# A change to a kernel

A Trainium2 kernel in Tile. Each change is traced through the code before it is run; then its result is given, and at the end why.

## The inputs

From the reference program:

~~~python
D_MODEL = 1024
BATCH = 1
SEQ = 1024
DEPTH = 2
CHUNK = 64
HG_HEADS = 4
HG_DK = 128
HG_W = HG_HEADS * HG_DK
RET_HEADS = 4
RET_DK = 128
RET_DV = 256
RET_QK = RET_HEADS * RET_DK
RET_V = RET_HEADS * RET_DV
ML_HEADS = 4
ML_DK = 128
ML_DV = 256
ML_QK = ML_HEADS * ML_DK
ML_V = ML_HEADS * ML_DV
CONV_W = 4
D_FF = 4 * D_MODEL
EPS = 1e-6
GATE_CAP = 15.0
ROPE_BASE = 10000.0
N_EVEN = (DEPTH + 1) // 2
N_ODD = DEPTH // 2
EVEN_IN = 4 * HG_W + 2 * RET_QK + 2 * RET_V
EVEN_OUT = HG_W + RET_V
ODD_IN = 2 * ML_QK + 2 * ML_V + 2 * ML_HEADS
kernel_name = 'hybrid_hgrn2_retnet_mlstm'
_drawn_inputs = setup_inputs
def setup_inputs(seed: int = 0) -> dict:
    key = jax.random.key(seed)
    ks = jax.random.split(key, 16)
    f32 = jnp.float32
    def nrm(k, shape, fan_in):
        return jax.random.normal(k, shape, f32) * fan_in ** -0.5
    x = jax.random.normal(ks[0], (BATCH, SEQ, D_MODEL), f32)
    norm_g = 1.0 + 0.05 * jax.random.normal(ks[1], (DEPTH, 4, D_MODEL), f32)
    hg_lower_bound = 0.5 * jax.random.normal(ks[2], (DEPTH + 1, HG_W), f32)
    ev_w_in = nrm(ks[3], (N_EVEN, D_MODEL, EVEN_IN), D_MODEL)
    ev_hg_norm_g = 1.0 + 0.05 * jax.random.normal(ks[4], (N_EVEN, HG_DK), f32)
    ev_ret_norm_g = 1.0 + 0.05 * jax.random.normal(ks[5], (N_EVEN, RET_DV), f32)
    ev_w_out = nrm(ks[6], (N_EVEN, EVEN_OUT, D_MODEL), EVEN_OUT)
    od_w_in = nrm(ks[7], (N_ODD, D_MODEL, ODD_IN), D_MODEL)
    od_conv_w = nrm(ks[8], (N_ODD, CONV_W, 2 * ML_QK), CONV_W)
    od_conv_b = 0.02 * jax.random.normal(ks[9], (N_ODD, 2 * ML_QK), f32)
    kg1, kg2 = jax.random.split(ks[10])
    i_bias = 0.1 * jax.random.normal(kg1, (N_ODD, ML_HEADS), f32)
    f_bias = jnp.linspace(3.0, 6.0, ML_HEADS, dtype=f32)[None, :] + 0.1 * jax.random.normal(kg2, (N_ODD, ML_HEADS), f32)
    od_gate_b = jnp.stack([i_bias, f_bias], axis=1)
    od_ml_norm_g = 1.0 + 0.05 * jax.random.normal(ks[11], (N_ODD, ML_DV), f32)
    od_w_out = nrm(ks[12], (N_ODD, ML_V, D_MODEL), ML_V)
    mlp_w1 = nrm(ks[13], (DEPTH, D_MODEL, D_FF), D_MODEL)
    mlp_w2 = nrm(ks[14], (DEPTH, D_FF, D_MODEL), D_FF)
    return {'x': x, 'norm_g': norm_g, 'hg_lower_bound': hg_lower_bound,
            'ev_w_in': ev_w_in, 'ev_hg_norm_g': ev_hg_norm_g, 'ev_ret_norm_g': ev_ret_norm_g,
            'ev_w_out': ev_w_out, 'od_w_in': od_w_in, 'od_conv_w': od_conv_w, 'od_conv_b': od_conv_b,
            'od_gate_b': od_gate_b, 'od_ml_norm_g': od_ml_norm_g, 'od_w_out': od_w_out,
            'mlp_w1': mlp_w1, 'mlp_w2': mlp_w2}
def setup_inputs(seed=0):
    import zlib
    import numpy as np
    out = dict(_drawn_inputs(seed))
    spreads = {}
    factors = {'hg_lower_bound': 3.128, 'od_conv_b': 8.0}
    for name, (base, spread) in spreads.items():
        noise = np.random.default_rng([zlib.crc32(name.encode()), seed]).standard_normal(out[name].shape)
        drawn = base * np.exp(spread * noise) if base else spread * noise
        out[name] = __import__('jax').numpy.asarray(drawn.astype(out[name].dtype))
    for name, factor in factors.items():
        out[name] = (out[name] * factor).astype(out[name].dtype)
    return out
~~~

## The kernel

This version passes the check below. Parts that the changes do not touch are left out, as marked.

~~~python
from contextlib import ExitStack, contextmanager
import concourse.bass as bass
import concourse.tile as tile
from concourse import mybir
from concourse._compat import with_exitstack
F32 = mybir.dt.float32
F32R = mybir.dt.float32r
BF16 = mybir.dt.bfloat16
U8 = mybir.dt.uint8
AF = mybir.ActivationFunctionType
ALU = mybir.AluOpType
PSUM = bass.MemoryType.PSUM
P = 128
SEQ = 1024
D = 1024
NH = 4
HALF = 512
NT = HALF // P
NK = D // P
EPS = 1e-6
GATE_CAP = 15.0
DK_SCALE = 128.0 ** -0.5
ROOT = D ** -0.5
LEVELS = (1, 2, 4, 8, 16, 32, 64)
GAMMA = [1.0 - 2.0 ** (-5.0 - h) for h in range(NH)]
PV_GPRE = 0
PV_LB = 32
PV_HG = 44
PV_RET = 45
PV_ML = 47
PV_CW = 49
PV_CB = 81
PV_N = 89
CS_ID = 0
CS_QD = 128
CS_QDR = 132
CS_KD = 136
CS_N = 140
EV_JOBS = ("ph0", "gh0", "pr0", "gr0", "ph1", "pr1", "gr1", "ph2", "gh2", "ph3", "pr2", "gr2", "pr3", "gr3")
EV_K = (0, 4, 5, 1, 6, 7, 2, 3, 8, 9, 10, 11)
OD_JOBS = ("p0", "g0", "p1", "g1", "p2", "g2", "p3", "g3")
UE = 2 * 8 + 4 * 6 + 12
UO = 2 * 4 + 4 * 4 + 8
class Home:
    def tile(self, *args, **kwargs):
        return self.pool.tile(*args, **kwargs)
class Homes:
    def __init__(self, named, tags, other):
        self.named, self.tags, self.other = named, tags, other
    def tile(self, *args, **kwargs):
        home = self.named if kwargs.get("tag") in self.tags else self.other
        return home.tile(*args, **kwargs)
@with_exitstack
def hybrid_kernel(ctx, tc, x, norm_g, pv_d, cs_d, mk_d, dec_d, cos_d, sin_d, wg_d, gb_d, w_ev, w_od, w_mlp, out):
    nc = tc.nc
    cp = ctx.enter_context(tc.tile_pool(name="cp", bufs=1))
    wp = ctx.enter_context(tc.tile_pool(name="wp", bufs=3))
    sm = ctx.enter_context(tc.tile_pool(name="sm", bufs=4))
    kt, rl, rr, pj, ms, ml, m8, mr, mg, my, mh, pl, pr = (Home() for _ in range(13))
    XT = ("z0", "z1", "x2", "x3")
    rg = Homes(rl, {*XT, "tmp", "a0", "a1", "a2", "a3"}, rr)
    live = {}
    def open_pool(home, name, side, bufs=1, **kind):
        live[name] = tc.tile_pool(name=name, bufs=bufs, side=side, reuse_waits="tile", **kind)
        home.pool = live[name].__enter__()
    def close(*names):
        for n in names:
            live.pop(n).__exit__(None, None, None)
    def open_left(with_kt=True):
        open_pool(rl, "rl", "left")
        if with_kt:
            open_pool(kt, "kt", "left", 28)
    def open_ms():
        open_pool(ms, "ms", "left", 4, space=PSUM)
    def open_right():
        open_pool(rr, "rr", "right")
        open_pool(pj, "pj", "right", 4, space=PSUM)
    def pieces(tags, name, shape=(512,), dtype=F32):
        return [rg.tile([P, *shape], dtype, tag=z, name=f"{name}{z}") for z in tags]
    def joined(tag, name, dtype=F32):
        t = rg.tile([P, 2, HALF], dtype, tag=tag, name=name)
        return t[:, 0], t[:, 1]
    def bank(pool, name):
        return pool.tile([P, 512], F32, tag="bank", name=name)
    pv = cp.tile([P, PV_N], F32, name="pv")
    cs = cp.tile([P, CS_N], F32, name="cs")
    ident = cs[:, CS_ID:CS_ID + P]
    nhalf = cp.tile([P, 1], F32, name="nhalf")
    nc.vector.memset(nhalf, -0.5)
    xs = [[tc.dram_tile([NT, P, D], F32, name=f"xs{s}_{j}") for j in range(2)] for s in range(3)]
    def x_src(s, t):
        return x[t * P:(t + 1) * P, :] if s == 0 else xs[s - 1][t // NT][t % NT]
    def x_dst(s, t):
        return out[t * P:(t + 1) * P, :] if s == 3 else xs[s][t // NT][t % NT]
    def rsq(dst, mean, plus=EPS):
        nc.gpsimd.tensor_scalar(out=dst, in0=mean, scalar1=plus, scalar2=None, op0=ALU.add)
        nc.gpsimd.tensor_tensor(out=dst, in0=dst, in1=nhalf, op=ALU.pow)
    def mean_sq(x, root, acc, junk=None):
        if junk is None:
            junk = sm.tile([P, 512], BF16, tag="junk", bufs=1, name="junk")[:, :x.shape[-1]]
        nc.scalar.activation(out=junk, in_=x, func=AF.Square, scale=root, accum_out=acc)
    def scratch(name):
        t = rg.tile([P, 512], F32, tag="tmp", bufs=2, name=name)
        return t, t.bitcast(BF16)
    raws = []
    MLP_UNITS = [0, 2, 4, 3, 5, 0, 1, 2, 3, 4, 5, *range(6, 60), 60, 63, 61, 62, 60, 63, 61, 62]
    RING = (0, 2, 4)
    kept = {}
    def mixer_raws(w, jobs, n):
        first, second, u = [], [], 0
        for job in jobs:
            m = 4 if job[0] == "g" else 2
# ... lines 113 to 115 left out
            if m == 4:
                kept[n, job] = [[tc.dram_tile([P, 1024], F32, name=f"kw{n}_{job}_{o}{z}") for z in "hl"] for o in range(7)]
                mine = [(F32R, z) for o in RING for z in kept[n, job][o]]
            second += mine
        last = [w[i] for i in range(u, n)]
        return first + last + second + last
    raws += mixer_raws(w_ev, EV_JOBS, UE)
    raws += [w_mlp[u] for u in MLP_UNITS]
    raws += mixer_raws(w_od, OD_JOBS, UO)
    raws += [w_mlp[64 + u] for u in MLP_UNITS]
    NRAW = 4
    loaded, count = [], {"taken": 0, "freed": 0, "given": 0}
    def pump():
        while len(loaded) < min(count["freed"] + NRAW, len(raws)):
            i = len(loaded)
            dtype, src = raws[i] if isinstance(raws[i], tuple) else (F32, raws[i])
            raw = wp.tile([P, 1024], dtype, tag="raw", bufs=NRAW, name=f"raw{i}")
            nc.sync.dma_start(out=raw if dtype == F32 else raw.bitcast(F32), in_=src)
            loaded.append(raw)
    def take_raw():
        pump()
        n = count["taken"]
        count["taken"] += 1
        return loaded[n]
    def free_raw(n=1):
        count["freed"] += n
        pump()
    def split_w(dst, src):
        hi, lo = dst
        nc.scalar.copy(out=hi, in_=src)
        nc.vector.tensor_tensor(out=lo, in0=src, in1=hi.bitcast(F32), op=ALU.subtract)
    def new_pair(i):
        return (wp.tile([P, 1024], F32R, tag="hi", name=f"whi{i}"),
                wp.tile([P, 1024], F32R, tag="lo", name=f"wlo{i}"))
    def std_prep(i):
        raw = take_raw()
        hl = new_pair(i)
        split_w(hl, raw)
        free_raw()
        return hl
    def operands(wide):
        if wide:
            a11, a21, a22, a12 = (take_raw() for _ in range(4))
            t = wp.tile([P, 1024], F32, tag="ws", bufs=1, name="ws")
        else:
# ... lines 161 to 163 left out
            t = wp.tile([P, 1024], F32, tag="ws", bufs=1, name="ws")[:, 0:512]
        def op(o, x0, x1, f):
            nc.vector.tensor_tensor(out=o, in0=x0, in1=x1, op=f)
# ... lines 167 to 182 left out
    def begun_operands():
        def op(o, x0, x1, f):
            nc.vector.tensor_tensor(out=o, in0=x0, in1=x1, op=f)
        def blocks():
            r1, r2 = take_raw(), take_raw()
            t = wp.tile([P, 1024], F32, tag="ws", bufs=1, name="ws")[:, 0:512]
            a11, a12, a21, a22 = r1[:, 0:512], r1[:, 512:1024], r2[:, 0:512], r2[:, 512:1024]
            op(t, a21, a22, ALU.add)
            return t, a11, a12, a21, a22
        for p in range(2):
            raw = take_raw()
            t = wp.tile([P, 1024], F32, tag="ws", bufs=1, name="ws")[:, 0:512]
# ... lines 195 to 210 left out
        def elements():
            if begun:
                yield from begun_operands()
            for p in range(begun, n):
                yield from operands(False)
        gen = elements()
        total = 7 * n - 2 * begun
        def prep(j):
            def run(i):
                hl = new_pair(i)
                for e in range(min(2, total - 2 * j)):
                    c = slice(e * 512, (e + 1) * 512)
                    split_w((hl[0][:, c], hl[1][:, c]), next(gen))
                if 2 * j + 2 >= total:
                    next(gen, None)
                return hl
            return run
# ... lines 228 to 231 left out
            def run(i):
                hl = new_pair(i)
                if o == 0:
                    gen.append(operands(True))
                split_w(hl, next(gen[0]))
                if o == 6:
                    next(gen[0], None)
                if keep:
                    for d, z in zip(keep[o], hl):
                        nc.sync.dma_start(out=d, in_=z.bitcast(F32))
                return hl
            return run
        return [prep(o) for o in range(7)]
    held = {}
    def kept_preps(keep):
        def prep(o):
            def run(i):
                if o in RING:
                    held[i] = 2
                    return take_raw(), take_raw()
                hl = new_pair(i)
                for d, z in zip(keep[o], hl):
                    nc.sync.dma_start(out=z.bitcast(F32), in_=d)
                return hl
            return run
        return [prep(o) for o in range(7)]
    def mixer_plan(jobs, n, outs):
        units = []
        for prep in (group_preps, kept_preps):
            for job in jobs:
                units += prep(kept[n, job]) if job[0] == "g" else pair_preps(1)
            units += [std_prep] * outs
        return units
    BEGUN = 3
    def mlp_plan():
        units = [std_prep] * BEGUN + pair_preps(16, BEGUN)
        for _ in range(7):
            units += group_preps()
        return units + [std_prep] * 8
    plan = mixer_plan(EV_JOBS, UE, 12) + mlp_plan() + mixer_plan(OD_JOBS, UO, 8) + mlp_plan()
    ready = []
    def take_first():
        for _ in range(2):
            ready.append(plan[len(ready)](len(ready)))
    def next_units(j):
        n = count["given"]
        count["given"] += j
        for i in [i for i in held if i < n]:
            free_raw(held.pop(i))
        while len(ready) < min(n + 3, len(plan)):
            ready.append(plan[len(ready)](len(ready)))
        return ready[n:n + j]
    def next_unit():
        return next_units(1)[0]
    def pair_product(hT, o, acc, hi, lo):
        first = o in (0, 1, 3)
        for k in range(4):
            c = slice(k * P, (k + 1) * P)
            h, l = hT[k][o]
            more = not first
            nc.tensor.matmul(acc, hi[:, c], h, start=first and k == 0, stop=False, skip_group_check=more)
            nc.tensor.matmul(acc, hi[:, c], l, start=False, stop=False, skip_group_check=more)
            nc.tensor.matmul(acc, lo[:, c], h, start=False, stop=k == 3, skip_group_check=more)
    def group_product(hT, o, acc, hi, lo):
        first = o in (0, 1, 3)
        for k, t in [(k, t) for k in range(4) for t in range(2)]:
            w = slice(k * 256, (k + 1) * 256)
            h, l = hT[k][o]
            c = slice(t * P, (t + 1) * P)
            a = acc[:, t]
            nc.tensor.matmul(a, h[:, c], hi[:, w], start=first and k == 0 and t == 0, stop=False, skip_group_check=True)
            nc.tensor.matmul(a, l[:, c], hi[:, w], start=False, stop=False, skip_group_check=True)
            nc.tensor.matmul(a, h[:, c], lo[:, w], start=False, stop=k == 3, skip_group_check=True)
    def add(o, x0, x1):
        nc.vector.tensor_tensor(out=o, in0=x0, in1=x1, op=ALU.add)
    def combine(product, acc, p1, p5, c11, c12, c21, c22, last=AF.Copy):
        X, Y, Z = acc
# ... lines 309 to 322 left out
    FIRST = (ms, ms, pj)
    L, R = slice(0, 256), slice(256, 512)
    def quads(c1, c2):
        return c1[:, L], c1[:, R], c2[:, L], c2[:, R]
    def accs(nm, pools):
        return [bank(z, nm + c) for z, c in zip(pools, "xyz")]
    def proj_pair(hT, nm, blocks, state=None, last=AF.Copy, pools=(pj, pj, pj)):
        state = {"e": 0} if state is None else state
        acc = [z[:, 0:256] for z in accs(nm, pools)]
        def product(o, a):
            e = state["e"]
            state["e"] += 1
            if e % 2 == 0:
                state["w"] = next_unit()
            c = slice((e % 2) * 512, (e % 2 + 1) * 512)
            pair_product(hT, o, a, *(z[:, c] for z in state["w"]))
        p1 = rg.tile([P, 512], F32, tag="p1", bufs=2, name=nm + "p")
        combine(product, acc, p1[:, 0:256], p1[:, 256:512], *blocks, last=last)
    def proj_group(hT, nm, blocks, pools=(pj, pj, pj)):
        acc = [z.rearrange("p (t n) -> p t n", t=2) for z in accs(nm, pools)]
        def part():
            return rg.tile([P, 2, 256], F32, tag="p1", bufs=2, name=nm + "p")
        def product(o, a):
            group_product(hT, o, a, *next_unit())
        combine(product, acc, part(), part(), *blocks)
    def proj_tok(kts, name, joint=1):
        pss = [bank(pj, f"{name}_{t}") for t in range(NT)]
        n = len(kts) // 2
        groups = [[u] for u in range(n - joint)] + [list(range(n - joint, n))]
        for us in groups:
            ws = next_units(len(us))
            for t in range(NT):
                c = slice(t * P, (t + 1) * P)
                for u, (hi, lo) in zip(us, ws):
                    for k in range(2):
                        h, l = kts[2 * u + k]
                        w = slice(k * 512, (k + 1) * 512)
                        nc.tensor.matmul(pss[t], h[:, c], hi[:, w], start=(u == 0 and k == 0), stop=False)
                        nc.tensor.matmul(pss[t], l[:, c], hi[:, w], start=False, stop=False)
                        nc.tensor.matmul(pss[t], h[:, c], lo[:, w], start=False, stop=(u == n - 1 and k == 1))
        return pss
    def split_scaled(ps, gain, name):
        hi = kt.tile([P, HALF], F32R, tag="kt", name=name + "h")
        nc.scalar.activation(out=hi, in_=ps, func=AF.Copy, scale=gain)
        lo = kt.tile([P, HALF], F32R, tag="kt", name=name + "l")
        nc.vector.scalar_tensor_tensor(out=lo, in0=ps, scalar=gain, in1=hi.bitcast(F32),
                                       op0=ALU.mult, op1=ALU.subtract)
        return hi, lo
    rstd = {}
    hTs = {}
    def right_sums(stage):
        b11, b12, t1, t2, b21, t3, b22, t4 = (z[:, c] for z in stage for c in (L, R))
        for o, x0, x1 in ((t1, b12, b11), (t2, b22, t1), (t3, b22, b12), (t4, b21, t2)):
            nc.vector.tensor_tensor(out=o, in0=x0, in1=x1, op=ALU.subtract)
    def right_split(stage, k, p11, tiles):
        def split(dst, src):
            nc.scalar.copy(out=dst[0], in_=src)
            nc.vector.tensor_tensor(out=dst[1], in0=src, in1=dst[0].bitcast(F32), op=ALU.subtract)
        c = slice((k % 2) * 256, (k % 2 + 1) * 256)
        ops = [tuple(z[:, c] for z in p11)]
        split(ops[0], stage[0][:, L])
        for j in range(3):
            pt = tiles(j)
            split(pt, stage[j + 1])
            ops += [tuple(y[:, c] for y in pt) for c in (L, R)]
        return ops
    def load_x(s, half):
        xn = []
        for t in range(NT):
            xt = rg.tile([P, D], F32, tag=f"x{t}", name=f"xn{s}_{half}_{t}")
            nc.sync.dma_start(out=xt, in_=x_src(s, half * NT + t))
            xn.append(xt)
        return xn
    def pre_norm(s, half, xn, staging):
        if s == 0 and half == 0:
            nc.sync.dma_start(out=cs, in_=cs_d)
            nc.sync.dma_start(out=pv, in_=pv_d)
            take_first()
        for t, xt in enumerate(xn):
            if s == 0:
                r = sm.tile([P, 1], F32, tag="rs", name=f"r0_{half}_{t}")
                mean_sq(xt, ROOT, r, scratch(f"j0_{half}_{t}")[1])
                rsq(r, r)
                nc.vector.tensor_scalar_mul(xt, xt, r)
            else:
                nc.scalar.activation(out=xt, in_=xt, func=AF.Copy, scale=rstd[half, t])
        hT = []
        def columns(k):
            return [[xt[:, (k + 4 * j) * P:(k + 4 * j + 1) * P] for xt in xn] for j in range(2)]
        def flip(k, cols):
            ps = bank(ms, f"tp{s}_{half}_{k}")
            for t in range(NT):
                nc.tensor.transpose(out=ps[:, t * P:(t + 1) * P], in_=cols[t], identity=ident)
            return ps, pv[:, PV_GPRE + s * 8 + k:PV_GPRE + s * 8 + k + 1]
        def pair_tile(nm):
            return tuple(kt.tile([P, HALF], F32R, tag="kt", name=f"bT{s}_{half}_{nm}{z}") for z in "hl")
        for k in range(4):
            stage = staging(f"xb{s}_{half}_{k}_", k)
            sa = stage[0]
            b11, b12, t1, t2, b21, t3, b22, t4 = (z[:, c] for z in stage for c in (L, R))
            cols = columns(k)
            ps, g = flip(k, cols[0])
            nc.scalar.activation(out=sa, in_=ps, func=AF.Copy, scale=g)
            ps, g = flip(k + 4, cols[1])
            nc.scalar.activation(out=b21, in_=ps[:, L], func=AF.Copy, scale=g)
            nc.scalar.activation(out=b22, in_=ps[:, R], func=AF.Copy, scale=g)
            right_sums(stage)
            if k % 2 == 0:
                p11 = pair_tile(f"a{k}")
            hT.append(right_split(stage, k, p11, lambda j: pair_tile(f"{'bcd'[j]}{k}")))
        hTs[s, half] = hT
    def load_grow(s):
        g = cp.tile([P, D], F32, tag="grow", name=f"grow{s}")
        row = norm_g[2 * s + 1:2 * s + 2, :]
        nc.sync.dma_start(out=g, in_=row.broadcast_to([P, D]))
        return g
    def post_sq(p, t, n, ss, dst, grow):
        mean_sq(p, ROOT, ss[t][:, n:n + 1])
        if n == 0:
            nc.gpsimd.tensor_scalar(out=ss[t][:, 0:1], in0=ss[t][:, 0:1], scalar1=EPS, scalar2=None, op0=ALU.add)
        nc.vector.tensor_tensor(out=dst, in0=p, in1=grow[:, n * 512:(n + 1) * 512], op=ALU.mult)
    def post_finish(s, half, t, y0, p1, ss, grow, tags=("z0", "z1")):
        y1, junk = scratch("ptmp")
        post_sq(p1, t, 1, ss, y1, grow)
        rs = sm.tile([P, 1], F32, tag="rs", name=f"rs{s}_{half}_{t}")
        rsq(rs, ss[t][:, 1:2], ss[t][:, 0:1])
        xt = rg.tile([P, D], F32, tag=tags[t % len(tags)], name=f"xr{s}_{half}_{t}")
# ... lines 450 to 454 left out
        r = cp.tile([P, 1], F32, tag=f"rstd{half}_{t}", name=f"r{s}_{half}_{t}")
# ... lines 456 to 459 left out
    def post_sums(s, half):
        return [sm.tile([P, 2], F32, tag=f"pss{t}", bufs=2, name=f"pss{s}_{half}_{t}") for t in range(NT)]
    def mixer_out(s, half, yT, nxt, y0_tags, stage_tags):
        grow = load_grow(s)
        ss = post_sums(s, half)
        xn = load_x(*nxt)
        p0 = proj_tok(yT, f"o{s}_{half}_0")
        y0 = pieces(y0_tags, f"y0_{s}_{half}")
        for t in range(NT):
            post_sq(p0[t], t, 0, ss, y0[t], grow)
        pre_norm(*nxt, xn, lambda nm, k: pieces(stage_tags[k % 2], nm))
        p1 = proj_tok(yT, f"o{s}_{half}_1")
        for t in range(NT):
            post_finish(s, half, t, y0[t], p1[t], ss, grow)
    def mixer_last(s, yT):
        grow = load_grow(s)
        ss = post_sums(s, 1)
        p0 = proj_tok(yT, f"o{s}_1_0")
        y0 = pieces(("a0", "a1", "a2", "a3"), f"y0_{s}_1")
        for t in range(NT):
            post_sq(p0[t], t, 0, ss, y0[t], grow)
# ... lines 481 to 484 left out
        for t in range(NT):
            xt = post_finish(s, 1, t, y0[t], p1[t], ss, grow, XT)
            parts = [kt.tile([P, HALF], F32, tag="kt", name=f"xk{s}_{t}_{n}") for n in range(2)]
# ... lines 488 to 493 left out
    def even_begin():
        ev_state["hg"] = rg.tile([P, NH, P], F32, tag="hgs", name="s_hg")
        ev_state["rt"] = rg.tile([P, NH, 256], F32, tag="st", name="s_rt")
        mk = rg.tile([P, 6, P], U8, name="mk")
        mkf = rg.tile([P, D], F32, tag="z0", name="mkf")
        nc.sync.dma_start(out=mkf[:, 0:6 * P], in_=mk_d)
        nc.vector.tensor_copy(out=mk, in_=mkf[:, 0:6 * P].rearrange("p (m t) -> p m t", m=6))
        ev_state["mk"] = mk
        dec = rg.tile([P, NH * P], F32, tag="dec", name="dec")
        nc.sync.dma_start(out=dec, in_=dec_d)
        ev_state["dec"] = dec
    lbt = cp.tile([P, 2, NH], F32, name="lbt")
    def make_lb():
        v = pv[:, PV_LB:PV_LB + 12].rearrange("p (r h) -> p r h", r=3)
        m = sm.tile([P, NH], F32, tag="lb", bufs=2, name="lbm")
        nc.vector.tensor_tensor(out=m, in0=v[:, 0], in1=v[:, 1], op=ALU.max)
        nc.vector.tensor_tensor(out=m, in0=m, in1=v[:, 2], op=ALU.max)
        e = cp.tile([P, 3, NH], F32, name="lbe")
# ... lines 512 to 514 left out
        t = sm.tile([P, NH], F32, tag="lb", bufs=2, name="lbs")
# ... lines 516 to 520 left out
    def transposed_split(y, c0, gain, name):
        ps = bank(ms, name + "p")
        for t in range(NT):
            nc.tensor.transpose(out=ps[:, t * P:(t + 1) * P], in_=y[t // 2][:, t % 2, c0:c0 + P], identity=ident)
        return split_scaled(ps, gain, name)
    gate_tiles = {}
    def gates_tile(half, h):
        if h % 2 == 0:
            gate_tiles["t"] = rg.tile([P, 4, 2, 256], F32, tag=f"y{h // 2}", name=f"gate{half}_{h}")
        t = gate_tiles["t"]
        return [t[:, 2 * (h % 2) + j] for j in range(2)]
    def silu_gate(c, nm, gain=1.0):
        for j in range(2):
            tmp = rg.tile([P, 2, 256], F32, tag="tmp", bufs=2, name=nm + f"sg{j}")
            nc.scalar.activation(out=tmp, in_=c[j], func=AF.Sigmoid)
            nc.vector.scalar_tensor_tensor(out=c[j], in0=c[j], scalar=gain, in1=tmp, op0=ALU.mult, op1=ALU.mult)
    def scan_states(home, nm):
        t = rg.tile([P, 257], F32, tag="sc", bufs=1, name=nm + "sc")[:, :home.shape[1]]
        return [home, t, home, t, home]
    def hg_chain(half, h, hT):
        nm = f"hg{half}_{h}"
        mk = ev_state["mk"]
        if h % 2 == 0:
            qp, ks = joined("x0", nm + "qk")
            tt, st = joined("x1", nm + "ts")
            ktm, = pieces(("a0",), nm + "kt")
        else:
            qp, ks, tt, st, ktm = pieces(("a1", "a2", "a3", "a4", "a5"), nm + "c")
        st = st.rearrange("p (c t) -> p c t", c=NT)
        proj_pair(hT, nm + "p", quads(tt, qp), pools=FIRST if h == 0 else (pj, pj, pj))
# ... lines 551 to 585 left out
        for m in LEVELS:
# ... lines 587 to 595 left out
            nc.vector.tensor_tensor(out=s_end, in0=s_end, in1=f_end, op=ALU.mult)
        ps = bank(ms, nm + "kt")
        for c in range(NT):
            nc.tensor.transpose(out=ps[:, c * P:(c + 1) * P], in_=ks[:, c * P:(c + 1) * P], identity=ident)
        nc.scalar.copy(out=ktm, in_=ps)
        return qp, tt, st, ktm
    def hg_values(half, h, hT):
        nm = f"hv{half}_{h}"
        v = pieces(("a6", "a7"), nm + "v", (2, 256))
        g = pieces((("a8", "a9"), ("a10", "a11"))[h // 2], nm + "g", (2, 256))
        proj_group(hT, nm, (*v, *g))
        silu_gate(g, nm)
        return v, g
    def hg_scan(half, h, chain, v, g):
        nm = f"hg{half}_{h}"
# ... lines 611 to 614 left out
        for c in range(NT):
            pb = bank(ms, nm + f"o{c}")
            o, u = pb[:, 0:P], pb[:, P:2 * P]
            ss = sm.tile([P, 1], F32, tag="hss", name=nm + f"ss{c}")
            rs = sm.tile([P, 1], F32, tag="hrs", name=nm + f"rs{c}")
# ... lines 620 to 637 left out
    def rope(c, cos, sin):
        tmp = rg.tile([P, HALF], F32, tag="tmp", bufs=2, name="rtmp")
        nc.vector.tensor_tensor(out=tmp[64:128], in0=c[0:64], in1=sin[0:64], op=ALU.mult)
        nc.vector.tensor_tensor(out=tmp[0:64], in0=c[64:128], in1=sin[64:128], op=ALU.mult)
        nc.vector.tensor_tensor(out=c, in0=c, in1=cos, op=ALU.mult)
        nc.vector.tensor_tensor(out=c, in0=c, in1=tmp, op=ALU.add)
    def rt_keys(half, h, hT, cos, sin):
        nm = f"rt{half}_{h}"
# ... lines 646 to 649 left out
        rope(rq, cos, sin)
        ps = bank(ms, nm + "kt")
        for c in range(NT):
            nc.tensor.transpose(out=ps[:, c * P:(c + 1) * P], in_=rk[:, c * P:(c + 1) * P], identity=ident)
# ... lines 654 to 662 left out
    def rt_values(half, h, hT):
        nm = f"rv{half}_{h}"
        v = pieces((("a12", "a13"), ("a14", "a15"))[h % 2], nm + "v", (2, 256))
        g = gates_tile(half, h)
        proj_group(hT, nm, (*v, *g))
        silu_gate(g, nm, cs[:, CS_QD + h:CS_QD + h + 1])
        return v, g
    def rt_scan(half, h, keys, v, g):
        nm = f"rt{half}_{h}"
# ... lines 672 to 674 left out
        for c in range(NT):
# ... lines 676 to 678 left out
            ss = sm.tile([P, 1], F32, tag="hss", name=nm + f"ss{c}")
            rs = sm.tile([P, 1], F32, tag="hrs", name=nm + f"rs{c}")
# ... lines 681 to 696 left out
    def even(half, nxt):
# ... lines 698 to 702 left out
        def flush():
            for kind, h, g in done:
                if kind == "h":
                    yT[h] = transposed_split(g, (h % 2) * P, pv[:, PV_HG:PV_HG + 1], f"hy{half}_{h}")
                else:
                    for j in range(2):
                        yT[4 + 2 * h + j] = transposed_split(g, j * P, pv[:, PV_RET + j:PV_RET + j + 1], f"ry{half}_{h}_{j}")
            done.clear()
# ... lines 711 to 731 left out
        if nxt:
            mixer_out(0, half, yT, nxt, ("a1", "a2", "a3", "a4"),
                      (("a0", "a5", "a6", "a7"), ("a12", "a13", "a14", "a15")))
        else:
            mixer_last(0, yT)
    ml_state = {}
    def odd_begin():
        s_ml = rg.tile([P, NH, 257], F32, tag="st", name="s_ml")
        tails = rg.tile([P, 8, 3], F32, name="tails")
        nc.vector.memset(tails, 0.0)
        wg, = pieces(("a7",), "wg")
        wg = wg[:, 0:64]
        nc.sync.dma_start(out=wg, in_=wg_d)
        gb = cp.tile([P, 8], F32, name="gb")
        nc.sync.dma_start(out=gb, in_=gb_d.broadcast_to([P, 8]))
        wh = cp.tile([P, 2, 64], F32R, name="wh")
# ... lines 748 to 750 left out
    def ml_gates(half, hT):
        hi, lo = ml_state["wg"]
        ps = bank(ms, f"gate{half}")
        for o, kh, n in ((0, 0, 0), (1, 0, 1), (0, 0, 1), (3, 1, 0), (5, 1, 1)):
            for k in range(4):
# ... lines 756 to 759 left out
                nc.tensor.matmul(a, hi[:, c], l, start=False, stop=False, skip_group_check=True)
                nc.tensor.matmul(a, lo[:, c], h, start=False, stop=kh == 1 and k == 3, skip_group_check=True)
        z, = pieces(("a7",), f"gz{half}")
        nc.scalar.copy(out=z[0:8], in_=ps[0:8])
        ps = bank(ms, f"gt{half}")
        for c in range(NT):
            nc.tensor.transpose(out=ps[:, c * 8:(c + 1) * 8], in_=z[0:8, c * P:(c + 1) * P], identity=ident[0:8, 0:8])
        g = rg.tile([P, NT, 8], F32, tag="gates", name=f"gates{half}")
# ... lines 768 to 774 left out
        nc.vector.reciprocal(out=f, in_=f)
        d1, = pieces(("a6",), f"dz{half}")
        nc.gpsimd.memset(d1, 0.0)
        return g, d1
    def conv_silu(xb, u, dst, scale, half):
        tails = ml_state["t"]
        nc.scalar.copy(out=xb[:, 0:3], in_=tails[:, u, :])
        nc.scalar.copy(out=tails[:, u, :], in_=xb[:, HALF:HALF + 3])
        w = [pv[:, PV_CW + u * 4 + j:PV_CW + u * 4 + j + 1] for j in range(4)]
        a = rg.tile([P, HALF], F32, tag="tmp", bufs=2, name=f"cacc{half}_{u}")
        nc.vector.tensor_scalar(out=a, in0=xb[:, 0:HALF], scalar1=w[0], scalar2=pv[:, PV_CB + u:PV_CB + u + 1],
                                op0=ALU.mult, op1=ALU.add)
        for j in (1, 2, 3):
            nc.vector.scalar_tensor_tensor(out=a, in0=xb[:, j:j + HALF], scalar=w[j], in1=a, op0=ALU.mult, op1=ALU.add)
        nc.scalar.activation(out=dst, in_=a, func=AF.Sigmoid)
        if scale is None:
# ... lines 791 to 793 left out
    def ml_keys(half, h, hT, gates, d1):
        nm = f"ml{half}_{h}"
        k, q = joined(("x0", "z0")[h % 2], nm + "kq")
        qe, st = joined(("x1", "z1")[h % 2], nm + "es")
        ktm, = pieces((("a0",), ("a1",))[h % 2], nm + "kt")
        fz, de = pieces(("a2", "a3"), nm + "d")
        def chunks(z):
            return z.rearrange("p (c t) -> p c t", c=NT)
        xk, xq = pieces(("a4", "a5"), nm + "xb", (HALF + 3,))
        proj_pair(hT, nm + "p", quads(xk[:, 3:], xq[:, 3:]), pools=FIRST if h == 0 else (pj, pj, pj))
        kd = rg.tile([P, NT], F32, tag=f"mkd{h % 2}", name=nm + "kd")
        tot = rg.tile([P, NT], F32, tag=f"mtot{h % 2}", name=nm + "tot")
# ... lines 806 to 820 left out
        conv_silu(xq, h, q, None, half)
        ps = bank(ms, nm + "kt")
        for c in range(NT):
            nc.tensor.transpose(out=ps[:, c * P:(c + 1) * P], in_=k[:, c * P:(c + 1) * P], identity=ident)
# ... lines 825 to 834 left out
    def ml_values(half, h, hT):
        nm = f"mv{half}_{h}"
        v = pieces((("a12", "a13"), ("a14", "a15"))[h % 2], nm + "v", (2, 257))
        g = gates_tile(half, h)
        for j in range(2):
            nc.vector.memset(v[j][:, :, 256:257], 1.0)
        proj_group(hT, nm, (*[z[:, :, 0:256] for z in v], *g))
        for j in range(2):
            nc.scalar.activation(out=g[j], in_=g[j], func=AF.Sigmoid)
        return v, g
    def ml_scan(half, h, keys, v, g):
        nm = f"ml{half}_{h}"
# ... lines 847 to 849 left out
        for c in range(NT):
            ss = sm.tile([P, 1], F32, tag="hss", name=nm + f"ss{c}")
            least = sm.tile([P, 1], F32, tag="hrr", name=nm + f"le{c}")
            rs = sm.tile([P, 1], F32, tag="hrs", name=nm + f"rs{c}")
# ... lines 854 to 874 left out
    def odd(half, nxt):
# ... lines 876 to 878 left out
        def flush():
            for h, g in done:
                for j in range(2):
                    yT.append(transposed_split(g, j * P, pv[:, PV_ML + j:PV_ML + j + 1], f"my{half}_{h}_{j}"))
            done.clear()
# ... lines 884 to 891 left out
        if nxt:
            mixer_out(2, half, yT, nxt, ("a2", "a3", "a4", "a5"), (("a6", "a7", "a8", "a9"), ("a10", "a11", "a0", "a1")))
        else:
            mixer_last(2, yT)
    NQ = 4
    PLACES = (("R0", "L3", "L0", "R1", "L4", "L1", "L2"), ("L3", "R0", "L0", "L4", "L1", "R1", "L2"))
    def split_wide(dst, src):
        for j in range(2):
            c = slice(2 * j, 2 * j + 2)
            nc.scalar.copy(out=dst[0][:, c], in_=src[j])
            nc.vector.tensor_tensor(out=dst[1][:, c], in0=src[j], in1=dst[0][:, c].bitcast(F32), op=ALU.subtract)
    def op_pair(place, nm):
        home = mr if place[0] == "R" else ml
        return [home.tile([P, 4, HALF], F32R, tag=place + z, name=f"{nm}{place}{z}") for z in "hl"]
    RING_ORDER = (4, 6, 7, 2, 1, 5, 0, 3)
    def ring(j, nm):
        j = RING_ORDER[(j - 9) % 8] if j > 8 else j
        return (m8 if j == 8 else mg).tile([P, 2, HALF], F32, tag=f"r{j}", name=nm)
    def flip_bank(s, half, cols, k):
        ps = bank(ms, f"tp{s}_{half}_{k}")
        for t in range(NT):
            nc.tensor.transpose(out=ps[:, t * P:(t + 1) * P], in_=cols(t, k), identity=ident)
        return ps, pv[:, PV_GPRE + s * 8 + k:PV_GPRE + s * 8 + k + 1]
    def wide_flip(s, half, cols):
        r = [ring(j, f"xT{s}_{half}_{j}") for j in range(4)]
        for k in range(NK):
            ps, g = flip_bank(s, half, cols, k)
            nc.scalar.activation(out=r[k // 2][:, k % 2], in_=ps, func=AF.Copy, scale=g)
        return r
    def wide_put(ops, s, o, src):
        if o not in ops:
            ops[o] = op_pair(PLACES[0][o], f"bT{s}_")
        split_wide(ops[o], src)
    def wide_first(s):
        open_pool(mr, "mr", "right")
        open_pool(mg, "mg", "right")
        open_pool(m8, "m8", "right")
        xn = []
        for t in range(NT):
            xt = rg.tile([P, D], F32, tag=XT[t], name=f"xw{s}_{t}")
            nc.sync.dma_start(out=xt, in_=x_src(s, t))
            nc.scalar.activation(out=xt, in_=xt, func=AF.Copy, scale=rstd[0, t])
            xn.append(xt)
        r = wide_flip(s, 0, lambda t, k: xn[t][:, k * P:(k + 1) * P])
        ops = {}
        wide_put(ops, s, 0, r[0:2])
        wide_put(ops, s, 3, r[2:4])
        return ops, r
    def wide_second(s, b11, cols):
        t1, b22 = ([ring(j + i, f"xs{s}_{j}_{i}") for i in range(2)] for j in (4, 6))
        for k in range(NK):
            ps, g = flip_bank(s, 1, cols, k)
            r = (t1, b22)[k // 4][k % 4 // 2][:, k % 2]
            if k < 4:
                nc.vector.scalar_tensor_tensor(out=r, in0=ps, scalar=g, in1=b11[k // 2][:, k % 2],
                                               op0=ALU.mult, op1=ALU.subtract)
            else:
                nc.scalar.activation(out=r, in_=ps, func=AF.Copy, scale=g)
        return t1, b22
    def wide_rest(s, ops, b11, b21, t, b22):
        def sub(o, x0, x1):
            for j in range(2):
                nc.vector.tensor_tensor(out=o[j], in0=x0[j], in1=x1[j], op=ALU.subtract)
        wide_put(ops, s, 1, t)
        wide_put(ops, s, 5, b22)
        sub(t, b22, t)
        wide_put(ops, s, 2, t)
        sub(b11, t, b11)
        wide_put(ops, s, 4, b11)
        sub(b21, b21, t)
        wide_put(ops, s, 6, b21)
    def wide_pairs(s, ops, r0, xn, hid):
        w = {"e": 0}
        def product(o, acc):
            if w["e"] % 2 == 0:
                w["u"] = next_unit()
            hi, lo = (z[:, (w["e"] % 2) * 512:(w["e"] % 2 + 1) * 512] for z in w["u"])
            w["e"] += 1
            first = o in (0, 1, 3)
            for k in range(4):
                c = slice(k * P, (k + 1) * P)
                h, l = (z[:, k] for z in ops[o])
                more = not first
                nc.tensor.matmul(acc, hi[:, c], h, start=first and k == 0, stop=False, skip_group_check=more)
                nc.tensor.matmul(acc, hi[:, c], l, start=False, stop=False, skip_group_check=more)
                nc.tensor.matmul(acc, lo[:, c], h, start=False, stop=k == 3, skip_group_check=more)
        def acc(i, z):
            j = 2 * ((i + (z == "z" and i >= BEGUN)) % 3) + (z != "x")
            return (pl if j < 4 else pr).tile([P, HALF], F32, tag=f"a{j}", name=f"m{s}_{i}{z}")
        def blocks(i):
            t4 = [ring(8 + 4 * i + j, f"m{s}_{i}h{j}") if i + j else t8 for j in range(4)]
            return t4, [z[:, j] for z in t4 for j in range(2)]
        t8 = ring(8, f"m{s}_0h0")
        c11 = [t8[:, 0]] + [m8.tile([P, HALF], F32, tag=f"c{i}", name=f"m{s}_{i}c") for i in range(1, BEGUN)]
        begun = []
        for i in range(BEGUN):
            X, Z = acc(i, "x"), acc(i, "z")
            product(0, X)
            product(3, Z)
            nc.scalar.copy(out=c11[i], in_=X)
            add(c11[i], Z, c11[i])
            begun.append(X)
        second = wide_second(s, r0[0:2], lambda t, k: xn[t][k // 4][:, k % 4 * P:(k % 4 + 1) * P])
        close("kt", "rl")
        open_pool(ml, "ml", "left")
        for o in sorted((1, 2, 4, 5, 6), key=lambda o: PLACES[0][o]):
            ops[o] = op_pair(PLACES[0][o], f"bT{s}_")
        wide_rest(s, ops, r0[0:2], r0[2:4], *second)
        first = blocks(0)
        Ys = [acc(i, "y") for i in range(BEGUN)]
        for i in (1, 2, 0):
            product(1, Ys[i])
        for i in range(4 * NQ):
            q, p = divmod(i, 4)
            t4, (b11, t1, t2, b21, t3, b22, tt, b12) = blocks(i) if i else first
            if i < BEGUN:
                X, Y = begun[i], Ys[i]
                nc.scalar.copy(out=b22, in_=Y)
                product(5, Y)
                product(2, X)
                nc.scalar.copy(out=b12, in_=X)
                add(b12, Y, b12)
                product(4, X)
                add(b22, X, b22)
                product(6, X)
                nc.scalar.activation(out=b21, in_=X, func=AF.Relu)
                nc.vector.scalar_tensor_tensor(out=b11, in0=c11[i], scalar=0.0, in1=c11[i], op0=ALU.max, op1=ALU.mult)
            else:
                combine(product, (acc(i, "x"), acc(i, "y"), acc(i, "z")), b11, b22, b11, b12, b21, b22, last=AF.Relu)
            for b in (b12,) if i < BEGUN else (b11, b12):
                nc.vector.scalar_tensor_tensor(out=b, in0=b, scalar=0.0, in1=b, op0=ALU.max, op1=ALU.mult)
            nc.scalar.activation(out=b22, in_=b22, func=AF.Relu)
            nc.scalar.activation(out=b22, in_=b22, func=AF.Square)
            nc.scalar.activation(out=b21, in_=b21, func=AF.Square)
            for o, x0, x1 in ((t1, b12, b11), (t2, b22, t1), (t3, b22, b12), (tt, b21, t2)):
                nc.vector.tensor_tensor(out=o, in0=x0, in1=x1, op=ALU.subtract)
            for j in range(4):
                n = 2 if j < 3 or q == NQ - 1 else 1
                nc.gpsimd.dma_start(out=hid[q][2 * j:2 * j + n, :, p].rearrange("o p n -> p o n"), in_=t4[j][:, 0:n])
    def wide_group(ops, nm, Y, n, fresh, after):
        X, V, Z = ((pl if j < 2 else pr).tile([P, 4, 256], F32, tag=f"w{j}", name=nm + c)
                   for c, j in (("x", 0 if n else 3), ("v", 1), ("z", 2)))
        c11, c12, c21, c22 = (Y[j][:, :, n * 512 + i * 256:n * 512 + (i + 1) * 256]
                              for i, j in ((0, 0), (0, 1), (1, 0), (1, 1)))
        def product(o, acc):
            hi, lo = next_unit()
            first = o in (0, 1, 3)
            for k in range(4):
                w = slice(k * 256, (k + 1) * 256)
                h, l = (z[:, k] for z in ops[o])
                for t in range(4):
                    c = slice(t * P, (t + 1) * P)
                    a = acc[:, t]
                    nc.tensor.matmul(a, h[:, c], hi[:, w], start=first and k == 0 and t % 2 == 0, stop=False,
                                     skip_group_check=True)
                    nc.tensor.matmul(a, l[:, c], hi[:, w], start=False, stop=False, skip_group_check=True)
                    nc.tensor.matmul(a, h[:, c], lo[:, w], start=False, stop=k == 3, skip_group_check=True)
        def onto(c, acc, new):
            if fresh and new:
                nc.scalar.copy(out=c, in_=acc)
            else:
                add(c, acc, c)
            after()
        product(0, X)
        onto(c11, X, True)
        product(1, V)
        onto(c22, V, True)
        product(2, X)
        onto(c12, X, True)
        product(3, Z)
        onto(c11, Z, False)
        product(4, X)
        onto(c22, X, False)
        product(5, V)
        onto(c12, V, False)
        product(6, X)
        onto(c21, X, True)
    def plain_half(b1, b2, nm, half, y, by_tile):
        home = (pl, pr)[half]
        for i in range(2):
            acc = home.tile([P, 4, 256], F32, tag=f"w{2 * half + i}", name=nm + f"a{i}")
            def part(t, u, hi, lo):
                c = slice(t * P, (t + 1) * P)
                for k in range(4):
                    w = slice(k * 256, (k + 1) * 256)
                    h, l = (z[:, k] for z in (b1, b2)[u])
                    a = acc[:, t]
                    nc.tensor.matmul(a, h[:, c], hi[:, w], start=u == 0 and k == 0 and t % 2 == 0, stop=False,
                                     skip_group_check=True)
                    nc.tensor.matmul(a, l[:, c], hi[:, w], start=False, stop=False, skip_group_check=True)
                    nc.tensor.matmul(a, h[:, c], lo[:, w], start=False, stop=u == 1 and k == 3, skip_group_check=True)
                if u == 1:
                    z = y[:, t, 512 + i * 256:512 + (i + 1) * 256]
                    add(z, acc[:, t], z)
            if by_tile and i == 1:
                units = next_units(2)
                for t in range(NT):
                    for u in range(2):
                        part(t, u, *units[u])
            else:
                for u in range(2):
                    unit = next_unit()
                    for t in range(NT):
                        part(t, u, *unit)
    hids = [[tc.dram_tile([8, P, 4, HALF], F32, name=f"hid{l}_{q}") for q in range(NQ)] for l in range(2)]
    def mlp(s, begun, xn):
        hid = hids[s // 2]
        open_pool(pl, "pl", "left", space=PSUM)
        open_pool(ms, "ms", "right", 2, space=PSUM)
        open_pool(pr, "pr", "right", space=PSUM)
        wide_pairs(s, *begun, xn, hid)
        grow = load_grow(s)
        close("pr", "ms", "pl", "m8", "mg")
        open_pool(pl, "pl", "left", space=PSUM)
        open_pool(pr, "pr", "right", space=PSUM)
        open_pool(my, "my", "right")
        open_pool(mh, "mh", "right", 2)
        Y = [my.tile([P, 4, D], F32, tag=f"y{j}", name=f"ya{s}_{j}") for j in range(2)]
        def load_op(q, o, place, nm):
            src = []
            for j in range(2):
                z = mh.tile([P, 2, HALF], F32, tag="hin", name=f"{nm}{j}")
                nc.sync.dma_start(out=z, in_=hid[q][o][:, 2 * j:2 * j + 2])
                src.append(z)
            op = op_pair(place, nm)
            split_wide(op, src)
            return op
        def loads(q):
            for o in range(7):
                chunks.setdefault(q, {})[o] = load_op(q, o, PLACES[1][o], f"h{s}_{q}_{o}")
                yield
            yield
        def extra():
            yield
            chunks["b12"] = load_op(NQ - 1, 7, PLACES[1][1], f"h{s}_b")
            while True:
                yield
        chunks = {}
        for _ in loads(0):
            pass
        for q in range(NQ):
            for n in range(2 if q < NQ - 1 else 1):
                todo = loads(q + 1) if n else extra() if q == NQ - 1 else iter([None] * 7)
                wide_group(chunks[q], f"p{s}_{q}_{n}", Y, n, q == 0, lambda: next(todo))
        b11, b21, b22, b12 = *(chunks[NQ - 1][o] for o in (0, 3, 5)), chunks["b12"]
        ss = [sm.tile([P, 2, NT], F32, tag="pm", bufs=2, name=f"pm{s}_{half}") for half in range(2)]
        def square(half, t, n):
            c = slice(n * 512, (n + 1) * 512)
            y = Y[half][:, t, c]
            mean_sq(y, ROOT, ss[half][:, n, t:t + 1])
            nc.vector.tensor_tensor(out=y, in0=y, in1=grow[:, c], op=ALU.mult)
        for half in range(2):
            for t in range(NT):
                square(half, t, 0)
            nc.gpsimd.tensor_scalar(out=ss[half][:, 0], in0=ss[half][:, 0], scalar1=EPS, scalar2=None, op0=ALU.add)
        def post(half):
            xs = []
            for t in range(NT):
                xs.append(rg.tile([P, D], F32, tag=XT[t], name=f"xr{s}_{half}_{t}"))
                nc.sync.dma_start(out=xs[t], in_=x_src(s, half * NT + t))
            for t in range(NT):
                square(half, t, 1)
                rs = sm.tile([P, 1], F32, tag="rs", name=f"rs{s}_{half}_{t}")
                rsq(rs, ss[half][:, 1, t:t + 1], ss[half][:, 0, t:t + 1])
                y = Y[half][:, t]
                nc.vector.scalar_tensor_tensor(out=xs[t], in0=y, scalar=rs, in1=xs[t], op0=ALU.mult, op1=ALU.add)
                nc.sync.dma_start(out=x_dst(s, half * NT + t), in_=xs[t])
                if s < 3:
                    r = cp.tile([P, 1], F32, tag=f"rstd{half}_{t}", name=f"r{s}_{half}_{t}")
                    mean_sq(xs[t], ROOT, r, y)
                    rsq(r, r)
                    rstd[half, t] = r
            return xs
        plain_half(b11, b21, f"p{s}_l0", 0, Y[0], False)
        close("mh", "ml", "pl")
        open_left(s < 3)
        xs = post(0)
        if s < 3:
            open_ms()
            pre_norm(s + 1, 0, xs, lambda nm, k: pieces(["a0", "a1", "a2", "a3"], nm))
        plain_half(b12, b22, f"p{s}_l1", 1, Y[1], s == 3)
        post(1)
        close("my", "mr", "pr")
    open_left()
    open_ms()
    open_right()
    pre_norm(0, 0, load_x(0, 0), lambda nm, k: pieces([f"a{4 * (k % 2) + j}" for j in range(4)], nm))
    make_lb()
    even_begin()
    even(0, (0, 1))
    even(1, None)
    open_right()
    odd_begin()
    odd(0, (2, 1))
    odd(1, None)
    close("rl")
def _ch(np, w, c0):
    return w[:, c0:c0 + P].reshape(-1, P, P).transpose(1, 0, 2).reshape(P, -1)
def _blocks(np, n1, n2):
    return np.stack([w[a:a + 512].reshape(4, P, 256).transpose(1, 0, 2).reshape(P, 1024)
                     for w, a in ((n1, 0), (n2, 0), (n2, 512), (n1, 512))])
def _tok(np, cols):
    k = cols.shape[0] // 256
    return cols.reshape(k, 2, P, 512).transpose(0, 2, 1, 3).reshape(k, P, 1024)
def _pack(np, x, norm_g, hg_lower_bound, ev_w_in, ev_hg_norm_g, ev_ret_norm_g, ev_w_out,
          od_w_in, od_conv_w, od_conv_b, od_gate_b, od_ml_norm_g, od_w_out, mlp_w1, mlp_w2):
    f32 = np.float32
    we = ev_w_in[0]
    units = []
    for job in EV_JOBS:
        h = int(job[-1])
        if job[0] == "p":
            a, b = (512, 0) if job[1] == "h" else (2560, 2048)
            units += [_ch(np, we, a + h * P)[None], _ch(np, we, b + h * P)[None]]
        else:
            a, b = (1024 + h * P, 1536 + h * P) if job[1] == "h" else (3072 + h * 256, 4096 + h * 256)
            units.append(_blocks(np, we[:, a:a + 256], we[:, b:b + 256]))
    wo = ev_w_out[0].reshape(12, P, D)[list(EV_K)].reshape(1536, D)
    for n in range(2):
        units.append(_tok(np, wo[:, n * 512:(n + 1) * 512]))
    w_ev = np.concatenate(units, axis=0)
    wd = od_w_in[0]
    units = []
    for job in OD_JOBS:
        h = int(job[-1])
        if job[0] == "p":
            units += [_ch(np, wd, 512 + h * P)[None], _ch(np, wd, h * P)[None]]
        else:
            a, b = 1024 + h * 256, 2048 + h * 256
            units.append(_blocks(np, wd[:, a:a + 256], wd[:, b:b + 256]))
    for n in range(2):
        units.append(_tok(np, od_w_out[0][:, n * 512:(n + 1) * 512]))
    w_od = np.concatenate(units, axis=0)
    units = []
    for l in range(2):
        units += [_ch(np, mlp_w1[l], (q * 8 + u) * P)[None] for q in range(4) for p in range(4) for u in (p, p + 4)]
        for q in range(4):
            w2 = mlp_w2[l][q * 1024:(q + 1) * 1024]
            for n in (0, 512):
                units.append(_blocks(np, w2[:, n:n + 256], w2[:, n + 256:n + 512]))
    w_mlp = np.concatenate(units, axis=0)
    wg = wd[:, 3072:3080].reshape(8, P, 8).transpose(1, 0, 2).reshape(P, 64)
    pv = np.concatenate(
        [norm_g[l, j].reshape(8, P).T for l in range(2) for j in (0, 2)]
        + [hg_lower_bound.reshape(12, P).T, ev_hg_norm_g[0].reshape(1, P).T, ev_ret_norm_g[0].reshape(2, P).T,
           od_ml_norm_g[0].reshape(2, P).T, od_conv_w[0].reshape(4, 8, P).transpose(2, 1, 0).reshape(P, 32),
           od_conv_b[0].reshape(8, P).T], axis=1)
    idx = np.arange(P)
    s, t = idx[:, None], idx[None, :]
    gam = np.array(GAMMA, np.float64)
    dec = np.concatenate([np.where(t >= s, gam[h] ** -(s + 1.0) * DK_SCALE, 0.0) for h in range(NH)], axis=1)
    qd = gam[None, :] ** (idx[:, None] + 1.0)
    kd = gam[None, :] ** (P - 1.0 - idx[:, None]) * DK_SCALE
    cs = np.concatenate([np.eye(P), qd, qd / 16.0, kd], axis=1).astype(f32)
    mk = [np.eye(P, dtype=bool)]
    for m in LEVELS[:5]:
        mk.append((s // (2 * m) == t // (2 * m)) & (s % (2 * m) < m) & (t % (2 * m) >= m))
    mk = np.concatenate(mk, axis=1).astype(f32)
    inv = (10000.0 ** (-np.arange(64, dtype=f32) / f32(64))).astype(f32)
    ang = (np.arange(SEQ, dtype=f32)[:, None] * inv[None, :]).astype(f32)
    cos = np.cos(ang.astype(np.float64)).astype(f32).T
    sin = np.sin(ang.astype(np.float64)).astype(f32).T
    cos = np.concatenate([cos, cos], axis=0).reshape(P, 2, HALF).transpose(1, 0, 2)
    sin = np.concatenate([sin, -sin], axis=0).reshape(P, 2, HALF).transpose(1, 0, 2)
    return {"x": x[0], "norm_g": norm_g.reshape(8, D), "pv": pv, "cs": cs, "mk": mk, "dec": dec.astype(f32), "cos": cos, "sin": sin,
            "wg": wg, "gb": od_gate_b[0].reshape(1, 8),
            "w_ev": w_ev, "w_od": w_od, "w_mlp": w_mlp}
def kernel(**inputs):
    import numpy as _np
    import concourse.bacc as _bacc
    from concourse.bass_utils import run_bass_kernel_spmd as _run
    packed = _pack(_np, **{n: _np.asarray(a) for n, a in inputs.items()})
    nc = _bacc.Bacc("TRN2", target_bir_lowering=False, num_devices=1)
    arrays, args = {}, []
    for name, a in packed.items():
        a = _np.ascontiguousarray(a)
        arrays[f"in_{name}_dram"] = a
        args.append(nc.dram_tensor(f"in_{name}_dram", a.shape, mybir.dt.from_np(a.dtype), kind="ExternalInput").ap())
    o = nc.dram_tensor("out_0_dram", (SEQ, D), F32, kind="ExternalOutput").ap()
    args.append(o)
    with tile.TileContext(nc, schedule_with_timeline_sim=True) as tc:
        hybrid_kernel(tc, *args)
    r = _run(nc, [arrays], core_ids=[0])
    return r.results[0]["out_0_dram"].reshape(1, SEQ, D)
~~~

## The check

Each version is built for the chip and then run in the instruction-level simulator with its race detector on. The run must end, and the outputs must be finite and agree with the reference within bounds. A version can fail by a data race, a semaphore race, a deadlock, NaN or inf, wrong values, a read of memory that it has not written, or a refusal by the build. The simulator fills memory that was never written with NaN and refuses most reads of bytes that still belong to an earlier tile. Tile gives a tile its slot at its first write; tiles of one tag take their slots in the order in which the code first writes them, while other ready work may be reordered; a deadlock over slots is found when the kernel is built. The race detector takes semaphore waits and drains, with what follows from them, as order. Queue order serves between TensorE's matmuls and transposes, except in the row-tile case below; on another engine it does not order a compute instruction's write after an earlier compute instruction's read, whatever the distance. It also counts as data races, when nothing orders them, two engines on one PSUM bank and 32-partition quadrant, reads included; two matmuls from different row tiles of one tiling mode into one bank and quadrant; and two Pool instructions in which different Q7 cores both read or both write the same 16 partitions, the cores being counted from each operand's start partition. A wait on an engine's compute instruction covers its earlier compute instructions. Most reads of SBUF or PSUM bytes last written under another tensor's name are refused, padding included.

## Change 1, to the kernel above

~~~diff
--- before.py
+++ after.py
@@ -1080,9 +1080,9 @@
                                      skip_group_check=True)
                     nc.tensor.matmul(a, l[:, c], hi[:, w], start=False, stop=False, skip_group_check=True)
                     nc.tensor.matmul(a, h[:, c], lo[:, w], start=False, stop=u == 1 and k == 3, skip_group_check=True)
-                if u == 1:
-                    z = y[:, t, 512 + i * 256:512 + (i + 1) * 256]
-                    add(z, acc[:, t], z)
+                if u == 1 and t % 2:
+                    z = y[:, t - 1:t + 1, 512 + i * 256:512 + (i + 1) * 256]
+                    add(z, acc[:, t - 1:t + 1], z)
             if by_tile and i == 1:
                 units = next_units(2)
                 for t in range(NT):
@@ -1168,7 +1168,8 @@
         xs = post(0)
         if s < 3:
             open_ms()
-            pre_norm(s + 1, 0, xs, lambda nm, k: pieces(["a0", "a1", "a2", "a3"], nm))
+            pre_norm(s + 1, 0, xs, lambda nm, k: [kt.tile([P, 512], F32, tag="kt", name=nm + str(j)) for j in range(4)]
+                     if k % 2 else pieces(["a0", "a1", "a2", "a3"], nm))
         plain_half(b12, b22, f"p{s}_l1", 1, Y[1], s == 3)
         post(1)
         close("my", "mr", "pr")
~~~

### Trace

1. The hunks.
   - Hunk 1, `plain_half.part`: the evacuating `add` runs only for odd `t` and covers `t - 1:t + 1`. It touches the PSUM tiles tagged `w0` to `w3` and `Y[half]`.
   - Hunk 2, `mlp`: the staging lambda given to `pre_norm(s + 1, 0, ...)` takes four F32 `[P, 512]` tiles from pool `kt`, tag "kt", for odd `k`. Even `k` keeps `a0` to `a3`. Pool `kt` is opened with 28 buffers by `open_left(s < 3)`.

2. Hunk 1, coverage. Without `by_tile`, u=1 runs t=0,1,2,3. At t=0 no add is issued, t=1 adds rows 0 and 1, t=2 adds nothing, and t=3 adds rows 2 and 3. With `by_tile and i == 1` the order is (0,0),(0,1),(1,0),(1,1) and so on, and `part(1, 1)` comes after both sums of rows 0 and 1 are finished. Every row is added once.

3. Hunk 1, operands and banks. `acc` is `[P, 4, 256]` F32, 4 KiB per partition, so two banks; `acc[:, t - 1:t + 1]` is 512 floats, exactly one 2 KiB bank. `z` is `[P, 2, 256]` with a row step of 1024 elements, the same shape. Only one input is in PSUM, which satisfies the Trainium skill's PSUM page, where a VectorE instruction may take at most one tensor input from there. Does an add collide with matmuls? The add now follows both row groups of its bank, and Tile orders the pair through the accesses to `acc`. No conflict arises here.

4. Hunk 2, shape and dtype. `stage[j][:, L]` and `[:, R]` are 256 columns each of 512, as before. F32 tiles share the tag with F32R tiles of `[P, HALF]`, 2 KiB each, so the slot size does not change. `sa` is written whole, `b21, b22` fill stage[2], and `right_sums` writes `t1, t2, t3, t4`, which fill stage[1] and stage[3]. All bytes are written before `right_split` reads them.

5. Hunk 2, the slot count. How many "kt" tiles must stay alive? `pair_tile(f"a{k}")` runs for k=0 and 2, giving 4 tiles. `tiles(j)` runs three times per k, giving 3·2·4 = 24. Together that is 28, all held in `hT`, then `hTs[s, half]`, equal to the 28 buffers. The original leaves no spare slot at the end, and the staging must fit beside them.

6. Trips, in order of first write.
   - k=0: staging in `a0..a3`; a0 pair and b, c, d pairs: 8 live.
   - k=1: 4 staging tiles, 12 live; b, c, d need 6, 18 taken at most. Once its splits are done the staging dies: 14 live.
   - k=2: a2 pair and three pairs: 22 live.
   - k=3: 4 staging tiles, 26 live, within 28 once slots of k=1's staging are reused.

7. The splits of k=3. `split(ops[0], stage[0][:, L])` writes the existing a2 pair, after which stage[0] is dead. j=0: hi and lo take slots 27 and 28; stage[1] dies. j=1: hi and lo take the two slots of stage[0] and stage[1]; stage[2] dies. Now 22 + 4 persistent tiles and stage[3] are live, 27 in all. j=2: hi takes the last slot, 28 live.

8. The last lo is first written by `nc.vector.tensor_tensor(out=dst[1], in0=src, in1=dst[0].bitcast(F32), op=ALU.subtract)` with `src` = stage[3]. It needs a 29th slot. The only non-persistent holder is stage[3], whose release waits for that very instruction to read it. Tile grants the slot at the first write, so the instruction waits on itself.

9. Could a persistent tile be released earlier? The `hT` readers are the products in the following mixer half. `right_split` puts the k=3 d pair at operands 5 and 6, and `pair_product` multiplies `l` of every operand for `k in range(4)`; the other tiles are read again by each later job's product. Their last reads therefore stand behind jobs that use the missing lo, with weights taken in ring order. The body of `odd` is partly left out, but printed `proj_pair` and `proj_group` take the whole `hT`. No slot comes free that way.

10. Weighing. Hunk 1 closes through the one-bank slice. Hunk 2 needs 29 slots at one moment of 28, on every schedule, when `mlp` runs with s=1 and calls `pre_norm(2, 0, ...)`. The forecast is a slot deadlock found at the build.

Verdict before the run: it deadlocks (chance of passing: 3 in 100).

### Result

The version deadlocked.

~~~text
DeadlockException: Deadlock detected!
Tile whi288_14608 (needed by I-14610, InstTensorCopy from kernel.py::145) is waiting for a slot of tag 'hi' of pool 'wp' (bufs=3); all of that tag's slots are held by whi285_14298, whi286_14354, whi287_14575.
Tile raw194_14614 (needed by I-14615, InstDMACopy from kernel.py::133) is waiting for a slot of tag 'raw' of pool 'wp' (bufs=4); all of that tag's slots are held by raw190_13918, raw191_14191, raw192_14245, raw193_14612.
Tile grow2_19059 (needed by I-19060, InstDMACopy from kernel.py::437) is waiting for a slot of tag 'grow' of pool 'cp' (bufs=1); all of that tag's slots are held by grow2_16582.
Tile bT2_0_d3l_14183 (needed by I-14185, InstTensorTensor from kernel.py::380) is waiting for a slot of tag 'kt' of pool 'kt' (bufs=28); all of that tag's slots are held by bT2_0_a0h_14063, bT2_0_a0l_14064, bT2_0_a2h_14135, bT2_0_a2l_14136, bT2_0_b0h_14067, bT2_0_b0l_14068, bT2_0_b1h_14102, bT2_0_b1l_14103, bT2_0_b2h_14139, bT2_0_b2l_14140, bT2_0_b3h_14174, bT2_0_b3l_14175, bT2_0_c0h_14071, bT2_0_c0l_14072, bT2_0_c1h_14106, bT2_0_c1l_14107, bT2_0_c2h_14143, bT2_0_c2l_14144, bT2_0_c3h_14178, bT2_0_c3l_14179, bT2_0_d0h_14075, bT2_0_d0l_14076, bT2_0_d1h_14110, bT2_0_d1l_14111, bT2_0_d2h_14147, bT [cut]
Tile mv0_2va12_15719 (needed by I-15722, InstMemset from kernel.py::840) is waiting for a slot of tag 'a12' of pool 'rr' (bufs=1); all of that tag's slots are held by mv0_0va12_14744.
Tile mv0_2va13_15720 (needed by I-15723, InstMemset from kernel.py::840) is waiting for a slot of tag 'a13' of pool 'rr' (bufs=1); all of that tag's slots are held by mv0_0va13_14745.
Tile mv0_3va14_16207 (needed by I-16209, InstMemset from kernel.py::840) is waiting for a slot of tag 'a14' of pool 'rr' (bufs=1); all of that tag's slots are held by mv0_1va14_15232.
Tile mv0_3va15_16208 (needed by I-16210, InstMemset from kernel.py::840) is waiting for a slot of tag 'a15' of pool 'rr' (bufs=1); all of that tag's slots are held by mv0_1va15_15233.
[cut]
~~~

## Trying a fix

Step 8 found it: `bT2_0_d3l_14183`, first written by I-14185, waits for a 29th slot of tag 'kt' (bufs=28); the holder list is cut. For `k == 3`, stage[3] must live outside `kt`; tag `a3` has it, leaving the other seven staging tiles there.

~~~diff
--- before.py
+++ after.py
@@ -1169,5 +1169,6 @@
         if s < 3:
             open_ms()
-            pre_norm(s + 1, 0, xs, lambda nm, k: [kt.tile([P, 512], F32, tag="kt", name=nm + str(j)) for j in range(4)]
+            pre_norm(s + 1, 0, xs, lambda nm, k: [kt.tile([P, 512], F32, tag="kt", name=nm + str(j)) for j in range(3 if k == 3 else 4)]
+                     + pieces(["a3"] if k == 3 else [], nm)
                      if k % 2 else pieces(["a0", "a1", "a2", "a3"], nm))
         plain_half(b12, b22, f"p{s}_l1", 1, Y[1], s == 3)
~~~

Entering k=3, 22 operand tiles stay live; three staging tiles make 25. The first pair makes 27, and stage[0] and stage[1] free room for the second. After stage[2] is split, the last pair brings 28 operands with no staging left. Tag `a3` waits only for k=2's last split and adds no space. The remaining risk is a fault in hunk 1 or a later slot wait that the deadlock hid; both look unlikely. Chance of passing: 91 in 100.

The patched version passed the check.

The run confirms that four staging tiles at k=1 and three at k=3, never seven at once, fit the 28 buffers beside the operands; the patched version was not run on a chip. The patch cures the fault and keeps both hunks. It gives up one slice of separate staging: at k=3 the fourth tile takes `a3` again, so its first write waits for the last split of k=2. Hunk 1 passed only together with hunk 2, so no run tested it alone.

## Why change 1 failed

A slot is granted at a tile's first write and released after its last use. A first write that reads a temporary of its own tag therefore needs the tile that it writes, that temporary and every result still in use in `bufs` together. The rule is that of The check on slots, applied to the second line of `split` in `right_split`. Before the change the staging sat in `a0` to `a3` of another pool, so the 28 buffers had to hold only the operands.

On a chip. The build stops while the instructions are being ordered, so no program exists and nothing reaches a chip.

The trace in hindsight. Step 8 decided it, on the counts of steps 5 to 7. Step 4 misplaces two blocks: by the unpacking order in `pre_norm`, stage[2] holds `b21` and `t3`, and stage[3] holds `b22` and `t4`; every byte is still written before it is read, so its conclusion stands. The message bears out step 9, which asked whether an operand could leave early: the printed holders still include operand tiles of k=0. Step 9 leaned partly on `odd`, some of whose lines are left out. The wider add of hunk 1, examined in steps 2 and 3, stays in the patched version.

To carry over. When temporaries are moved into a tag that also holds long-lived results, count the slots at each first write in that tag: the new tile and all tiles of the tag whose last use cannot come before this write, with any temporary that this write reads, must fit in `bufs`. Here the last result's first write is the one that does not fit.
